# A change to a kernel

A Trainium2 kernel in Tile for eight cores. Each change is traced through the code before it is run; then its result is given, and at the end why.

## The inputs

From the reference program:

~~~python
D_MODEL = 1024
BATCH = 1
SEQ = 2048
DEPTH = 1
HEAD_DIM = 64
W_A = D_MODEL // 4
W_B = D_MODEL // 2
W_C = D_MODEL // 4
NH_A = W_A // HEAD_DIM
NH_B = W_B // HEAD_DIM
NG_C = 4
G_C = W_C // NG_C
N_HEADS_TOTAL = NH_A + NH_B + W_C // HEAD_DIM
MIX_WIDTH = W_A + W_B + W_C
IN_COLS = 2 * W_A + 3 * W_B + W_C
CHUNK = 128
SB_BLOCK = 128
POOL_WINDOWS = (2, 4, 8, 16)
D_FF = ((8 * D_MODEL // 3) + 127) // 128 * 128
CONV_WIDTH = 3
EPS = 1e-6
kernel_name = "hybrid_sgu_stickbreak_pool_convffn"
_drawn_inputs = setup_float32
def setup_float32(seed: int = 0) -> dict:
    key = jax.random.key(0)
    ks = jax.random.split(key, 16)
    f32 = jnp.float32
    def nrm(k, shape, scale):
        return jax.random.normal(k, shape, f32) * scale
    return {
        "x": nrm(ks[0], (BATCH, SEQ, D_MODEL), 1.0),
        "norm1_g": 1.0 + nrm(ks[1], (DEPTH, D_MODEL), 0.05),
        "w_in": nrm(ks[2], (DEPTH, D_MODEL, IN_COLS), D_MODEL ** -0.5),
        "sgu_norm_g": 1.0 + nrm(ks[3], (DEPTH, W_A), 0.05),
        "sgu_w": nrm(ks[4], (DEPTH, NH_A, CHUNK, CHUNK), 0.05),
        "sgu_b": 1.0 + nrm(ks[5], (DEPTH, NH_A, CHUNK), 0.05),
        "pool_w": nrm(ks[6], (DEPTH, NG_C, G_C, G_C), G_C ** -0.5),
        "pool_scale": 1.0 + nrm(ks[7], (DEPTH, W_C), 0.05),
        "mix_norm_g": 1.0 + nrm(ks[8], (DEPTH, MIX_WIDTH), 0.05),
        "w_o": nrm(ks[9], (DEPTH, MIX_WIDTH, D_MODEL), MIX_WIDTH ** -0.5),
        "norm2_g": 1.0 + nrm(ks[10], (DEPTH, D_MODEL), 0.05),
        "w_up": nrm(ks[11], (DEPTH, D_MODEL, 2 * D_FF), D_MODEL ** -0.5),
        "conv_w": nrm(ks[12], (DEPTH, CONV_WIDTH, 2 * D_FF), CONV_WIDTH ** -0.5),
        "conv_b": nrm(ks[13], (DEPTH, 2 * D_FF), 0.01),
        "w_down": nrm(ks[14], (DEPTH, D_FF, D_MODEL), D_FF ** -0.5),
        "final_g": 1.0 + nrm(ks[15], (D_MODEL,), 0.05),
    }
def setup_float32(seed=0):
    import zlib
    import numpy as np
    out = dict(_drawn_inputs(seed))
    spreads = {}
    factors = {'sgu_norm_g': 8.0, 'sgu_b': 7.794, 'pool_scale': 3.039, 'conv_b': 8.0}
    for name, (base, spread) in spreads.items():
        noise = np.random.default_rng([zlib.crc32(name.encode()), seed]).standard_normal(out[name].shape)
        drawn = base * np.exp(spread * noise) if base else spread * noise
        out[name] = __import__('jax').numpy.asarray(drawn.astype(out[name].dtype))
    for name, factor in factors.items():
        out[name] = (out[name] * factor).astype(out[name].dtype)
    return out
def setup_inputs():
    return {k: jnp.asarray(v).astype(jnp.bfloat16) for k, v in setup_float32(0).items()}
~~~

## The kernel

This version passes the check below.

~~~python
from concourse import mybir, bass
F32 = mybir.dt.float32
BF16 = mybir.dt.bfloat16
AF = mybir.ActivationFunctionType
ALU = mybir.AluOpType
AX = mybir.AxisListType
P = 128
GROUPS = [list(range(8))]
EPS = 1e-6
NF = 22
def input_shard_spec():
    return {}
def _after(tc, later, earlier, why):
    tc.add_manual_dep(
        later.ins,
        earlier.ins.name,
        mybir.DependencyInfo(mybir.DependencyClass.NoSync, mybir.DependencyReason.DATA),
        reason=why,
    )
def kernel(tc, ins, outs):
    nc = tc.nc
    mm = nc.tensor.matmul
    out = outs[0]
    x = ins["x"]
    pid_sp = nc.sync.partition_id()
    pid_v = nc.vector.partition_id()
    from contextlib import ExitStack
    with ExitStack() as es:
        const = es.enter_context(tc.sbuf_pool(name="const", bufs=1))
        wts = es.enter_context(tc.sbuf_pool(name="wts", bufs=1))
        act = es.enter_context(tc.sbuf_pool(name="act", bufs=1))
        small = es.enter_context(tc.sbuf_pool(name="small", bufs=1))
        work = es.enter_context(tc.sbuf_pool(name="work", bufs=2))
        pmm = es.enter_context(tc.psum_pool(name="pmm", bufs=2))
        attn_psum = ExitStack()
        psz = attn_psum.enter_context(tc.psum_pool(name="psz", bufs=2))
        pav = attn_psum.enter_context(tc.psum_pool(name="pav", bufs=2))
        reg = es.enter_context(tc.sbuf_pool(name="reg", bufs=1))
        es.enter_context(tc.manual_schedule(engines={mybir.EngineType.PE}))
        class Region:
            def __init__(self, at, end):
                self.at, self.end = at, end
            def tile(self, shape, dtype, name):
                n = 4 if dtype == F32 else 2
                for d in shape[1:]:
                    n *= d
                t = reg.tile(shape, dtype, name=name, offset=self.at)
                self.at += -(-n // 32) * 32
                assert self.at <= self.end, name
                return t
        SP_BYTES, ALL_BYTES, WO_BYTES = 34816, 34816 + 40960, 34816 + 40960 + 16384
        REG_BYTES = WO_BYTES + 16384
        win = Region(SP_BYTES, ALL_BYTES)
        early = Region(9216, SP_BYTES)
        def _sync(later, earlier):
            tc.add_manual_dep(
                later.ins,
                earlier.ins.name,
                mybir.DependencyInfo(mybir.DependencyClass.Sync, mybir.DependencyReason.DATA),
                reason="bulk loads keep out of the way of the exchanges",
            )
        front = ExitStack()
        front.enter_context(tc.manual_schedule(engines={mybir.EngineType.DVE, mybir.EngineType.Activation}))
        xb = [act.tile([P, 1024], BF16, name=f"x{b}") for b in range(2)]
        w_in = ins["w_in"]
        stage = Region(ALL_BYTES, WO_BYTES).tile([P, 8, 1024], BF16, name="stage")
        w_qk = win.tile([P, 8, 8, 128], BF16, name="w_qk")
        w_v = win.tile([P, 8, 512], BF16, name="w_v")
        w_a = win.tile([P, 8, 512], BF16, name="w_a")
        win.at = SP_BYTES + 34816
        w_p = win.tile([P, 8, 256], BF16, name="w_p")
        wi = w_in[0].rearrange("(k p) c -> p k c", p=P)
        send = [early.tile([P, 8, 192], BF16, name=f"send{b}") for b in range(2)]
        early.at = SP_BYTES - 5632
        hT_all = act.tile([P, 2, 8, P], BF16, name="hT", tag="hT")
        hT = [hT_all[:, b, :, :] for b in range(2)]
        rowsg = early.tile([P, P], BF16, name="rowsg")
        rows1 = early.tile([P, P], BF16, name="rows1")
        rows2 = early.tile([P, P], BF16, name="rows2")
        sguw = early.tile([P, 4, P], BF16, name="sguw")
        xh = early.tile([P, 1024], BF16, name="xh")
        hTh = act.tile([P, 8, P], BF16, name="hTh", tag="yT1")
        heat = Region(0, 9216).tile([P, 512], BF16, name="heat")
        nc.vector.memset(heat[:], 1.0)
        warm = pav.tile([P, 512], F32, name="warm", tag="av")
        def heating(n):
            for _ in range(n):
                mm(warm[:], heat[:, 0:128], heat[:], start=True, stop=True)
        heating(12)
        nc.vector.memset(rowsg[:], 0.0)
        nc.vector.memset(rows1[:], 0.0)
        nc.vector.memset(rows2[:], 0.0)
        nc.scalar.dma_start(out=rowsg[0:8, :], in_=ins["norm1_g"][0].rearrange("(k p) -> k p", p=P))
        def load_x(b):
            nc.sync.dma_start(out=xb[b][:], in_=x[0, bass.ds(pid_sp * 128 + 1024 * b, 128), :])
        load_x(0)
        for c in range(4):
            nc.sync.dma_start(out=stage[:, 2 * c:2 * c + 2, :], in_=wi[:, 2 * c:2 * c + 2, 512:1536])
            if c == 2:
                load_x(1)
        nc.gpsimd.memset(xh[:], 0.0)
        for c in range(2):
            nc.sync.dma_start(out=w_v[:, 4 * c:4 * c + 4, :], in_=wi[:, 4 * c:4 * c + 4, 1536:2048])
        for c in range(2):
            nc.sync.dma_start(out=w_a[:, 4 * c:4 * c + 4, :], in_=wi[:, 4 * c:4 * c + 4, 0:512])
        nc.sync.dma_start(out=xh[0:16, :], in_=x[0, bass.ds(((pid_sp + 15) & 15) * 128 + 112, 16), :])
        nc.sync.dma_start(out=xh[16:32, :], in_=x[0, bass.ds(pid_sp * 128 + 1008, 16), :])
        second = []
        def dma2(**kw):
            second.append(nc.sync.dma_start(**kw))
        cw = ins["conv_w"]
        dma2(out=rows1[8:16, :], in_=ins["norm2_g"][0].rearrange("(k p) -> k p", p=P))
        dma2(out=rows1[16:24, :], in_=ins["mix_norm_g"][0].rearrange("(k p) -> k p", p=P))
        dma2(out=rows1[24:28, :], in_=ins["sgu_b"][0])
        dma2(out=sguw[:], in_=ins["sgu_w"][0].rearrange("h t s -> t h s"))
        sgug = const.tile([P, 256], BF16, name="sgug")
        dma2(out=sgug[:], in_=ins["sgu_norm_g"][0].partition_broadcast(P))
        dma2(out=w_p[:], in_=wi[:, :, 2048:2304])
        pscale = const.tile([P, 256], BF16, name="pscale")
        dma2(out=pscale[:], in_=ins["pool_scale"][0].partition_broadcast(P))
        poolw = const.tile([P, 2, 64], BF16, name="poolw")
        for g in range(4):
            dma2(out=poolw[64 * (g % 2):64 * (g % 2) + 64, g // 2, :], in_=ins["pool_w"][0, g])
        dma2(out=rows1[28:72, :], in_=ins["conv_b"][0].rearrange("(k p) -> k p", p=P))
        dma2(out=rows1[72:116, :], in_=cw[0, 0].rearrange("(k p) -> k p", p=P))
        dma2(out=rows2[0:44, :], in_=cw[0, 1].rearrange("(k p) -> k p", p=P))
        dma2(out=rows2[44:88, :], in_=cw[0, 2].rearrange("(k p) -> k p", p=P))
        fing = const.tile([P, 1024], BF16, name="fing")
        dma2(out=fing[:], in_=ins["final_g"][:].partition_broadcast(P))
        wup_d = ins["w_up"][0].rearrange("(k p) c -> p k c", p=P)
        NG = 6
        w_up = []
        late = Region(SP_BYTES, ALL_BYTES)
        g2reg = Region(WO_BYTES, REG_BYTES)
        bulk = []
        def bulk_dma(out_, in_):
            d = nc.sync.dma_start(out=out_, in_=in_)
            if len(bulk) >= 2:
                _sync(d, bulk[-2])
            for g in gate:
                _sync(d, g)
            bulk.append(d)
        gate = []
        def hold(inst):
            gate[:] = [inst]
        def load_up(g):
            n = min(4, NF - 4 * g) * P
            pair = []
            for h in range(2):
                t = (wts if g < 2 else g2reg if g == 2 else late).tile([P, 8, n], BF16, name=f"wup{g}_{h}")
                for k in range(0, 8, 4):
                    bulk_dma(t[:, k:k + 4, :], wup_d[:, k:k + 4, 2816 * h + 512 * g:2816 * h + 512 * g + n])
                pair.append(t)
            w_up.append(pair)
        def select01(t, pattern, base, cm, op=ALU.is_ge, inv=0.0, src=1.0):
            nc.gpsimd.memset(t, src)
            nc.gpsimd.affine_select(out=t, in_=t, pattern=pattern, compare_op=op, fill=inv, base=base, channel_multiplier=cm)
        ident = const.tile([P, P], BF16, name="ident")
        select01(ident[:], [[1, P]], 0, -1, op=ALU.is_equal)
        shift = const.tile([P, P], BF16, name="shift")
        select01(shift[:], [[1, P]], -64, -1, op=ALU.is_equal)
        tri = const.tile([P, P], BF16, name="tri")
        select01(tri[:], [[-1, P]], 0, 1, src=-8.0)
        never = const.tile([P, P], BF16, name="never")
        select01(never[:], [[1, P]], 0, -1, op=ALU.is_gt, inv=-1e30, src=0.0)
        nhalf = const.tile([P, 8], F32, name="nhalf")
        nc.gpsimd.memset(nhalf[:], -0.5)
        idx8 = small.tile([P, 8], F32, name="idx8")
        nc.gpsimd.iota(idx8[:], pattern=[[1, 8]], base=0, channel_multiplier=0, allow_small_or_imprecise_dtypes=True)
        gv = const.tile([P, 8], F32, name="gv")
        tp = pmm.tile([P, P], BF16, name="tpv", tag="mm")
        nc.tensor.transpose(tp[:], rowsg[:], ident[:])
        nc.vector.tensor_copy(gv[:], tp[:, 0:8])
        g1 = gv[:]
        def rms_scale(src, name):
            scr = work.tile([P, 1024], BF16, name="scr", tag="scr", bufs=1)
            ss = small.tile([P, 1], F32, name=f"ss_{name}")
            nc.scalar.activation(scr[:], src, AF.Square, scale=1.0 / 32, accum_out=ss[:])
            ms = small.tile([P, 1], F32, name=f"ms_{name}")
            nc.vector.tensor_scalar(ms[:], ss[:], EPS, None, ALU.add)
            rs = small.tile([P, 1], F32, name=f"rs_{name}")
            nc.gpsimd.tensor_tensor(rs[:], ms[:], nhalf[:, 0:1], ALU.pow)
            return rs
        def transpose_scale(src, dst, g, n=P, parts=(0, 1)):
            for c in parts:
                tp = pmm.tile([P, 4, P], BF16, name="tp", tag="mm")
                for k in range(4):
                    nc.tensor.transpose(tp[:, k, :], src[:, 512 * c + P * k:512 * c + P * k + P], ident[:])
                last = nc.vector.tensor_tensor(dst[:, 4 * c:4 * c + 4, :], tp[:, :, 0:n], g[:, 4 * c:4 * c + 4].unsqueeze(2).to_broadcast([P, 4, n]), ALU.mult)
            return last
        nc.gpsimd.memset(hTh[:], 0.0)
        def scaled(src, name):
            rs = rms_scale(src[:], name)
            xn = work.tile([P, 1024], BF16, name="xn")
            nc.vector.tensor_scalar(xn[:], src[:], rs[:], None, ALU.mult)
            return xn
        recv_all = act.tile([P, 16, 192], BF16, name="recv_all", tag="recv_gT")
        recv = [recv_all[:, 8 * b:8 * b + 8, :] for b in range(2)]
        def arrange(copy, c, q):
            copy(w_qk[:, 2 * c:2 * c + 2, :, 64 * q:64 * q + 64], stage[:, 2 * c:2 * c + 2, 512 * q:512 * q + 512].rearrange("p k (h d) -> p k h d", d=64))
        def qk_part(b, k):
            if k == 0:
                qk_ps[b] = [pav.tile([P, 4, P], F32, name="psqk", tag="av") for _ in range(2)]
            for h in range(8):
                mm(qk_ps[b][h // 4][:, h % 4, :], w_qk[:, k, h, :], hT[b][:, k, :], start=(k == 0 and h % 4 == 0), stop=(k == 7), skip_group_check=True)
            if k == 7:
                nc.vector.tensor_copy(send[b][:, 0:4, 0:128], qk_ps[b][0][:])
                nc.scalar.copy(send[b][:, 4:8, 0:128], qk_ps[b][1][:])
        def v_part(b):
            v_mm(b, range(8))
            send_qkv(b)
        def v_mm(b, ks):
            if ks[0] == 0:
                v_ps[b] = pmm.tile([P, 512], F32, name="pv", tag="mm")
            for k in ks:
                mm(v_ps[b][:], hT[b][:, k, :], w_v[:, k, :], start=(k == 0), stop=(k == 7))
        def send_qkv(b):
            pv = v_ps[b]
            sent = nc.vector.tensor_copy(send[b][:, :, 128:192], pv[:].rearrange("p (h d) -> p h d", d=64))
            if b == 0:
                for d in second:
                    _sync(d, sent)
            with tc.collective(replica_groups=GROUPS, shared_outs=[recv[b]], sems=1, stream=f"qkv{b}") as cc:
                inc = cc.remote_dma_broadcast_einops(recv[b], send[b][:], remote_sem=cc.sems[0], rearrange="R P S F -> S P R F")
                cc.wait_inc(cc.sems[0], inc, acquire=[recv[b]])
        qk_ps, v_ps = [None, None], [None, None]
        xn0 = scaled(xb[0], "x0")
        heating(2)
        arrange(nc.scalar.copy, 0, 1)
        arrange(nc.vector.tensor_copy, 0, 0)
        normed = transpose_scale(xn0, hT[0], g1)
        arrange(nc.scalar.copy, 1, 1)
        arrange(nc.vector.tensor_copy, 1, 0)
        heating(4)
        for k in range(4):
            qk_part(0, k)
        arrange(nc.scalar.copy, 2, 1)
        arrange(nc.vector.tensor_copy, 2, 0)
        for k in range(4, 6):
            qk_part(0, k)
        xn1 = scaled(xb[1], "x1")
        arrange(nc.vector.tensor_copy, 3, 0)
        arrange(nc.vector.tensor_copy, 3, 1)
        transpose_scale(xn1, hT[1], g1)
        for k in range(6, 8):
            qk_part(0, k)
        breg = Region(WO_BYTES, REG_BYTES)
        ph = breg.tile([P, 256], BF16, name="ph")
        def halo_square():
            halo_rs.append(rms_scale(xh[:], "xh"))
        def halo_scale():
            xn = work.tile([P, 1024], BF16, name="xn")
            nc.vector.tensor_scalar(xn[:], xh[:], halo_rs[0][:], hmask[:], ALU.mult, ALU.mult)
            halo_rs.append(xn)
        def halo_t(c):
            transpose_scale(halo_rs[1], hTh[:, :, 0:32], g1, 32, (c,))
        halo_rs = []
        def halo_pool():
            php = pmm.tile([P, 256], F32, name="php", tag="mm")
            for k in range(8):
                mm(php[:], hTh[:, k, :], w_p[:, k, :], start=(k == 0), stop=(k == 7))
            nc.vector.tensor_copy(ph[:], php[:])
        gelus = []
        btiles = [
            {
                n: breg.tile(shape, dt, name=f"{n}{b}")
                for n, shape, dt in (
                    ("uv", [P, 512], F32), ("sqv", [P, 4, 64], F32), ("vg", [P, 256], BF16),
                    ("yac", [P, 8, 64], F32), ("pb", [P, 256], BF16), ("dT", [P, 2, P], BF16), ("yn", [P, 512], BF16),
                )
            }
            for b in range(2)
        ]
        rates = {}
        def head_rate(src, name):
            sq = work.tile([P, 8, 64], F32, name="sq", tag="scr", bufs=1)
            nc.scalar.activation(sq[:], src, AF.Square, scale=0.125)
            ss = small.tile([P, 8], F32, name=f"hs_{name}")
            nc.vector.tensor_reduce(ss[:], sq[:], AX.X, ALU.add)
            nc.vector.tensor_scalar(ss[:], ss[:], EPS, None, ALU.add)
            rates[name] = small.tile([P, 8], F32, name=f"hr_{name}")
            nc.gpsimd.tensor_tensor(rates[name][:], ss[:], nhalf[:], ALU.pow)
        def head_scale(src, dst, name):
            nc.vector.tensor_tensor(dst, src, rates[name][:].unsqueeze(2).to_broadcast([P, 8, 64]), ALU.mult)
        pas = [None, None]
        def gate_in(b, half):
            if half == 0:
                pas[b] = pmm.tile([P, 512], F32, name="pa", tag="mm")
            for k in range(4 * half, 4 * half + 4):
                mm(pas[b][:], hT[b][:, k, :], w_a[:, k, :], start=(k == 0), stop=(k == 7))
            if half == 1:
                nc.vector.tensor_copy(btiles[b]["uv"][:], pas[b][:])
        def gelu(b):
            uv = btiles[b]["uv"]
            gelus.append(nc.scalar.activation(uv[:], uv[:], AF.Gelu))
        def pool_in(b):
            pp = pmm.tile([P, 256], F32, name="pp", tag="mm")
            for k in range(8):
                mm(pp[:], hT[b][:, k, :], w_p[:, k, :], start=(k == 0), stop=(k == 7))
            nc.vector.tensor_copy(btiles[b]["pb"][:], pp[:])
        sgu_rs = []
        def sgu_square(b):
            uv, sq = btiles[b]["uv"], btiles[b]["sqv"]
            v4 = uv[:, 256:512].rearrange("p (h d) -> p h d", d=64)
            nc.vector.tensor_tensor(sq[:], v4, v4, ALU.mult)
            ss = small.tile([P, 4], F32, name=f"sgs{b}")
            nc.vector.tensor_reduce(ss[:], sq[:], AX.X, ALU.add)
            nc.vector.tensor_scalar(ss[:], ss[:], 1.0 / 64, EPS, ALU.mult, ALU.add)
            rs = small.tile([P, 4], F32, name=f"sgr{b}")
            nc.gpsimd.tensor_tensor(rs[:], ss[:], nhalf[:, 0:4], ALU.pow)
            sgu_rs.append(rs)
        def sgu_scale(b):
            uv, sq, vg = btiles[b]["uv"], btiles[b]["sqv"], btiles[b]["vg"]
            v4 = uv[:, 256:512].rearrange("p (h d) -> p h d", d=64)
            nc.vector.tensor_tensor(sq[:], v4, sgu_rs[b][:].unsqueeze(2).to_broadcast([P, 4, 64]), ALU.mult)
            nc.vector.tensor_tensor(vg[:], sq[:].rearrange("p h d -> p (h d)"), sgug[:], ALU.mult)
        def sgu_mix(b):
            bt = btiles[b]
            uv, vg, yac = bt["uv"], bt["vg"], bt["yac"]
            pss = pmm.tile([P, 4, 64], F32, name="pss", tag="mm")
            for h in range(4):
                mm(pss[:, h, :], wmT[:, h, :], vg[:, 64 * h:64 * h + 64], start=(h == 0), stop=True, skip_group_check=True)
            nc.vector.tensor_tensor(yac[:, 0:4, :], pss[:], sgub.unsqueeze(2).to_broadcast([P, 4, 64]), ALU.add)
            nc.vector.tensor_tensor(yac[:, 0:4, :], yac[:, 0:4, :], uv[:, 0:256].rearrange("p (h d) -> p h d", d=64), ALU.mult)
        def gate_rate(b):
            head_rate(btiles[b]["yac"][:], f"ac{b}")
        def gate_scale(b):
            head_scale(btiles[b]["yac"][:], btiles[b]["yn"][:].rearrange("p (h d) -> p h d", d=64), f"ac{b}")
        def sgu_out(b):
            yn = btiles[b]["yn"]
            tp = pmm.tile([P, 4, P], BF16, name="tpy", tag="mm")
            for k in range(4):
                nc.tensor.transpose(tp[:, k, :], yn[:, P * k:P * k + P], ident[:])
            for a in range(2):
                gsl = gm[:, 6 * a:6 * a + 2].unsqueeze(2).to_broadcast([P, 2, P])
                nc.vector.tensor_tensor(yT[b][:, 6 * a:6 * a + 2, :], tp[:, 2 * a:2 * a + 2, :], gsl, ALU.mult)
        def pool_mix(b):
            bt = btiles[b]
            pb, dT = bt["pb"], bt["dT"]
            for q in range(2):
                pd = pmm.tile([P, 2, P], F32, name="pd", tag="mm")
                mm(pd[:], pb[:, P * q:P * q + P], band[b][:, 2 * q:2 * q + 2, :], start=True, stop=False)
                mm(pd[:, :, 0:16], ph[:, P * q:P * q + P], hband[b][:, 2 * q:2 * q + 2, :], start=False, stop=True)
                nc.vector.tensor_copy(dT[0:64, q, :], pd[0:64, 0, :])
                nc.vector.tensor_copy(dT[64:128, q, :], pd[64:128, 1, :])
        def pool_out(b):
            dT, yac = btiles[b]["dT"], btiles[b]["yac"]
            pc = pmm.tile([P, 2, P], F32, name="pc", tag="mm")
            for q in range(2):
                mm(pc[:, q, :], dT[:, q, :], pw[:, q, :], start=(q == 0), stop=True, skip_group_check=True)
            nc.vector.tensor_copy(yac[:, 4:8, :], pc[:].rearrange("p q (h d) -> p (q h) d", d=64))
        spp = [Region(0, 9216), Region(9216, SP_BYTES)]
        q2 = [None, None]
        sp = {}
        barrier = []
        yb_recv = [act.tile([P, 8, 64], BF16, name=f"ybr{b}") for b in range(2)]
        def phase(insts_prev, inst):
            for p_ in insts_prev:
                _after(tc, inst, p_, "activation table order")
        shifted = []
        areg = Region(SP_BYTES, ALL_BYTES)
        acc = {}
        def attn_prep(b):
            t = act.tile([P, 1024], BF16, name=f"q2_{b}", tag=f"qx{b}")
            for c in range(2):
                ps = psz.tile([P, 512], F32, name="psq", tag="z") if b == 0 else pmm.tile([P, 512], F32, name="psq", tag="mm")
                shifted.append(mm(ps[:], shift[:], recv[b][:, 4 * c:4 * c + 4, 0:128], start=True, stop=True))
                copy = nc.vector.tensor_copy if c == 0 else nc.scalar.copy
                copy(t[:, 512 * c:512 * c + 512], ps[:])
            for i in range(8 * b + 7, 8 * b - 1, -1):
                lo = 128 * i - 1024 * b
                a = areg.tile([P, 1024 - lo], BF16, name=f"acc{i}")
                nc.sync.dma_start(out=a[64:128, :], in_=t[64:128, lo:1024])
                nc.gpsimd.memset(a[0:64, 0:128], 0.0)
                acc[b, i] = a[:]
            if b == 1:
                a = areg.tile([P, 8, 1024], BF16, name="accs")
                nc.sync.dma_start(out=a[64:128, :, :], in_=t[64:128, :].unsqueeze(1).to_broadcast([64, 8, 1024]))
                for i in range(8):
                    acc[b, i] = a[:, i, :]
            q2[b] = t
        def kmat(i):
            return recv[i // 8][:, i % 8, 0:128]
        def chunks(lo):
            return [(max(lo, 512 * c), 512 * c + 512) for c in range(2) if 512 * c + 512 > lo]
        def attn_soft(b, i):
            lo = max(0, 128 * i - 1024 * b)
            ps = psz.tile([P, 1024], F32, name="z1", tag="z")
            for a, e in chunks(lo):
                mm(ps[:, a:e], kmat(i), q2[b][:, a:e], start=True, stop=True, skip_group_check=True)
            if i >= 8 * b:
                mm(ps[:, lo:lo + 128], ident[:], never[:], start=False, stop=True, skip_group_check=True)
            t = spp[b].tile([P, 1024 - lo], BF16, name=f"sp{b}_{i}")
            last = nc.scalar.activation(t[:], ps[:, lo:1024], AF.Softplus, scale=0.125)
            sp[b, i] = t
            if i > 0:
                sums.append((b, i, t, 1024 - lo))
            phase(barrier, last)
            softs.append(last)
        def add_sums(b, i, t, w):
            fold = work.tile([64, 1024], BF16, name="fold", bufs=2)
            nxt = acc[b, i - 1][0:64, -w:]
            nc.gpsimd.tensor_copy(fold[:, 0:w], t[64:128, :])
            if i == 8 * b + 7:
                nc.vector.tensor_tensor(nxt, fold[:, 0:w], t[0:64, :], ALU.add)
            else:
                nc.vector.tensor_tensor(fold[:, 0:w], fold[:, 0:w], t[0:64, :], ALU.add)
                nc.vector.tensor_tensor(nxt, acc[b, i][0:64, :], fold[:, 0:w], ALU.add)
        softs, exps = [], []
        def scores(b, i):
            lo = max(0, 128 * i - 1024 * b)
            s = sp[b, i]
            ps = psz.tile([P, 1024], F32, name="z2", tag="z")
            for a, e in chunks(lo):
                mm(ps[:, a:e], kmat(i), acc[b, i][:, a - lo:e - lo], start=True, stop=False, skip_group_check=True)
            if i >= 8 * b:
                mm(ps[:, lo:lo + 128], ident[:], never[:], start=False, stop=False, skip_group_check=True)
            for a, e in chunks(lo):
                mm(ps[:, a:e], tri[:], s[:, a - lo:e - lo], start=False, stop=True, skip_group_check=True)
            att = work.tile([P, 1024], BF16, name="att", bufs=3)
            ex = nc.scalar.activation(att[:, lo:1024], ps[:, lo:1024], AF.Exp, scale=0.125)
            phase(barrier, ex)
            exps.append(ex)
            return att
        av = [None, None]
        def values(b, i, att):
            if i == 8 * b + 7:
                av[b] = pav.tile([P, 8, 64], F32, name="av", tag="av")
            lo = max(0, 128 * i - 1024 * b)
            for j in range(7, lo // 128 - 1, -1):
                mm(av[b][:, j, :], att[:, 128 * j:128 * j + 128], recv[i // 8][:, i % 8, 128:192], start=(i == 8 * b + 7 and j == 7), stop=(i == 0), skip_group_check=True)
        def send_y(b):
            ysend = work.tile([P, 8, 64], BF16, name="ybs", tag="th")
            head_scale(av[b][:], ysend[:], f"b{b}")
            with tc.collective(replica_groups=GROUPS, shared_outs=[yb_recv[b]], sems=1, stream=f"y{b}") as cc:
                inc = cc.remote_dma_broadcast_einops(yb_recv[b], ysend[:], remote_sem=cc.sems[0], rearrange="R P S F -> S P R F")
                cc.wait_inc(cc.sems[0], inc, acquire=[yb_recv[b]])
        x2 = [None, None]
        halo = [act.tile([P, 9, 16], BF16, name=f"halo{b}") for b in range(2)]
        nc.gpsimd.memset(halo[0][:, 0, :], 0.0)
        def mix_t(b):
            tp = pmm.tile([P, 4, P], BF16, name="tpb", tag="mm")
            yb = yb_recv[b].rearrange("p h d -> p (h d)")
            for k in range(4):
                arrived = nc.tensor.transpose(tp[:, k, :], yb[:, P * k:P * k + P], ident[:])
            nc.vector.tensor_tensor(yT[b][:, 2:6, :], tp[:], gm[:, 2:6].unsqueeze(2).to_broadcast([P, 4, P]), ALU.mult)
            x2[b] = act.tile([P, 1024], F32, name=f"x2_{b}", tag=f"qx{b}")
            hold(arrived)
        def mix_o(b, c):
            po = pmm.tile([P, 512], F32, name="po", tag="mm")
            order = (0, 1, 6, 7, 2, 3, 4, 5)
            for n, k in enumerate(order):
                mm(po[:], yT[b][:, k, :], w_o[:, k, 512 * c:512 * c + 512], start=(n == 0), stop=(n == 7))
            nc.vector.tensor_tensor(x2[b][:, 512 * c:512 * c + 512], po[:], xb[b][:, 512 * c:512 * c + 512], ALU.add)
        mixed = [None, None]
        def mix_rate(b):
            rates[f"m{b}"] = rms_scale(x2[b][:], f"m{b}")
        def mix_scale(b):
            mixed[b] = work.tile([P, 1024], BF16, name="xn")
            nc.vector.tensor_scalar(mixed[b][:], x2[b][:], rates[f"m{b}"][:], None, ALU.mult)
        def mix_norm(b):
            transpose_scale(mixed[b], h2T[b][:, :, 2:130], g2)
            hs = small.tile([P, 8, 2], BF16, name=f"hs{b}")
            nc.vector.tensor_copy(hs[:], h2T[b][:, :, 128:130])
            if b == 1:
                nc.vector.tensor_copy(halo[1][:, 0, :], halo[0][:, 8, :])
            dst = halo[b][:, 1:9, :]
            with tc.collective(replica_groups=GROUPS, shared_outs=[dst], sems=1, stream=f"halo{b}") as cc:
                inc = cc.remote_dma_broadcast_einops(dst, hs[:].rearrange("p k c -> p (k c)"), remote_sem=cc.sems[0], repeat="R p f -> S p R f")
                cc.wait_inc(cc.sems[0], inc, acquire=[dst])
            nc.vector.tensor_copy(h2T[b][:, :, 0:2], halo[b][:, bass.ds(pid_v, 1), :].rearrange("p o (k c) -> p (o k) c", c=2))
        gT = [None]
        ffn_last = [None]
        silus = []
        def ffn(g, halves):
            if gT[0] is None:
                gT[0] = act.tile([P, NF, 2, P], BF16, name="gT", tag="recv_gT")
            hs = slice(halves[0], halves[-1] + 1)
            nh = len(halves)
            for j0 in range(4 * g, min(4 * g + 4, NF), 2):
                zc = [work.tile([P, 2, 2, P], BF16, name=f"zc{h}") for h in range(2)]
                for j in (j0, j0 + 1):
                    jj = j - 4 * g
                    for h in range(2):
                        pu = pff.tile([P, 2, 130], F32, name="pu", tag="pu")
                        for k in range(8):
                            ffn_last[0] = mm(pu[:, 0:nh, :], w_up[g][h][:, k, P * jj:P * jj + P], h2T_all[:, hs, k, :], start=(k == 0), stop=(k == 7), skip_group_check=True)
                        w0, w1, w2, bb = conv_scalars(h, j)
                        t1 = work.tile([P, 2, P], F32, name="t1", bufs=3)[:, 0:nh]
                        nc.scalar.activation(t1, pu[:, 0:nh, 2:130], AF.Identity, scale=w2, bias=bb)
                        nc.vector.scalar_tensor_tensor(t1, pu[:, 0:nh, 1:129], w1, t1, ALU.mult, ALU.add)
                        nc.vector.scalar_tensor_tensor(zc[h][:, j - j0, 0:nh], pu[:, 0:nh, 0:128], w0, t1, ALU.mult, ALU.add)
                th = work.tile([P, 2, 2, P], BF16, name="th", tag="th")
                phase(exps, nc.scalar.activation(th[:, :, 0:nh], zc[0][:, :, 0:nh], AF.Silu))
                nc.vector.tensor_tensor(gT[0][:, j0:j0 + 2, hs], th[:, :, 0:nh], zc[1][:, :, 0:nh], ALU.mult)
        ereg = Region(SP_BYTES, ALL_BYTES)
        def down(b):
            every = ereg.tile([P, 8, 1024], BF16, name=f"every{b}")
            x3 = x2[b]
            for c in range(2):
                pd = pmm.tile([P, 512], F32, name="pdn", tag="mm")
                for j in range(NF):
                    mm(pd[:], gT[0][:, j, b, :], w_dn[min(j // 7, 2)][:, j - 7 * min(j // 7, 2), 512 * c:512 * c + 512], start=(j == 0), stop=(j == NF - 1))
                nc.vector.tensor_tensor(x3[:, 512 * c:512 * c + 512], pd[:], x2[b][:, 512 * c:512 * c + 512], ALU.add)
            rs = rms_scale(x3[:], f"f{b}")
            o = work.tile([P, 1024], BF16, name="o", tag="scr", bufs=1)
            nc.vector.scalar_tensor_tensor(o[:], x3[:], rs[:], fing[:], ALU.mult, ALU.mult)
            with tc.collective(replica_groups=GROUPS, shared_outs=[every[:]], sems=1, stream=f"out{b}") as cc:
                inc = cc.remote_dma_broadcast_einops(every[:], o[:], remote_sem=cc.sems[0], repeat="R p f -> S p R f")
                cc.wait_inc(cc.sems[0], inc, acquire=[every[:]])
            nc.sync.dma_start(out=out[0, 1024 * b:1024 * b + 1024, :].rearrange("(r p) f -> p r f", p=P), in_=every[:])
        pos = const.tile([P, 4, 16], F32, name="pos")
        setup = nc.gpsimd.iota(pos[:], pattern=[[0, 4], [1, 16]], base=1, channel_multiplier=0, allow_small_or_imprecise_dtypes=True)
        _after(tc, setup, normed, "activations first")
        pidf = const.tile([P, 1], F32, name="pidf")
        nc.vector.tensor_copy(pidf[:], idx8[:, bass.ds(pid_v, 1)])
        pid128 = small.tile([P, 1], F32, name="pid128")
        _after(tc, nc.vector.tensor_scalar(pid128[:], pidf[:], 128.0, None, ALU.mult), normed, "activations first")
        hmask = const.tile([P, 1], F32, name="hmask")
        hm = small.tile([P, 1], F32, name="hm")
        _after(tc, nc.gpsimd.memset(hm[:], 1.0), normed, "activations first")
        nc.gpsimd.affine_select(out=hm[:], in_=hm[:], pattern=[[0, 1]], compare_op=ALU.is_ge, fill=0.0, base=-16, channel_multiplier=1)
        nc.vector.tensor_tensor(hmask[:], hm[:], pidf[:], ALU.max)
        nc.vector.tensor_scalar(hmask[:], hmask[:], 1.0, None, ALU.min)
        band = [win.tile([P, 4, P], BF16, name=f"band{b}") for b in range(2)]
        hband = [breg.tile([P, 4, 16], BF16, name=f"hband{b}") for b in range(2)]
        b01 = early.tile([P, 4, P], BF16, name="b01")
        h01 = [early.tile([P, 4, 16], BF16, name=f"h01_{b}") for b in range(2)]
        invc = early.tile([P, 4, 16], F32, name="invc")
        tmpb = early.tile([P, 4, 16], F32, name="tmpb")
        WINDOWS = (2, 4, 8, 16)
        _after(tc, nc.gpsimd.memset(b01[:], 1.0), normed, "activations first")
        nc.gpsimd.affine_select(out=b01[:], in_=b01[:], pattern=[[0, 4], [1, P]], compare_op=ALU.is_ge, fill=0.0, base=0, channel_multiplier=-1)
        for b in range(2):
            select01(h01[b][:], [[0, 4], [0, 16]], 15 + 16 * b, -1)
        for g, w in enumerate(WINDOWS):
            nc.gpsimd.affine_select(out=b01[:, g, :], in_=b01[:, g, :], pattern=[[-1, P]], compare_op=ALU.is_ge, fill=0.0, base=w - 1, channel_multiplier=1)
            for b in range(2):
                nc.gpsimd.affine_select(out=h01[b][:, g, :], in_=h01[b][:, g, :], pattern=[[-1, 16]], compare_op=ALU.is_ge, fill=0.0, base=w - 17 - 16 * b, channel_multiplier=1)
            nc.vector.tensor_scalar(invc[:, g, :], pos[:, g, :], pid128[:], float(w), ALU.add, ALU.min)
        nc.vector.reciprocal(invc[:], invc[:])
        nc.vector.tensor_tensor(tmpb[:], b01[:, :, 0:16], invc[:], ALU.mult)
        def bands():
            for g, w in enumerate(WINDOWS):
                nc.vector.scalar_tensor_tensor(band[1][:, g, :], b01[:, g, :], 1.0 / w, ident[:], ALU.mult, ALU.subtract)
                nc.vector.tensor_scalar(hband[1][:, g, :], h01[1][:, g, :], 1.0 / w, None, ALU.mult)
            nc.vector.tensor_copy(band[0][:], band[1][:])
            nc.vector.tensor_tensor(band[0][:, :, 0:16], tmpb[:], ident[:, 0:16].unsqueeze(1).to_broadcast([P, 4, 16]), ALU.subtract)
            nc.vector.tensor_tensor(hband[0][:], h01[0][:], invc[:], ALU.mult)
        pw = const.tile([P, 2, P], BF16, name="pw")
        nc.gpsimd.memset(pw[:], 0.0)
        def pool_weights():
            for g in range(4):
                a, q = 64 * (g % 2), g // 2
                nc.vector.tensor_tensor(pw[a:a + 64, q, a:a + 64], poolw[a:a + 64, q, :], pscale[a:a + 64, 64 * g:64 * g + 64], ALU.mult)
        v_part(0)
        halo_square()
        table = small.tile([P, 1], F32, name="table")
        nc.scalar.activation(table[:], nhalf[:, 0:1], AF.Softplus)
        bands()
        halo_scale()
        for k in range(8):
            qk_part(1, k)
        attn_prep(0)
        sums = []
        def settle(n):
            while len(sums) > n:
                add_sums(*sums.pop(0))
        ahead = {
            6: [lambda: v_mm(1, range(0, 4))],
            5: [lambda: v_mm(1, range(4, 8)), lambda: send_qkv(1)],
            2: [pool_weights],
            1: [lambda: attn_prep(1)],
        }
        for i in range(7, -1, -1):
            attn_soft(0, i)
            for fn in ahead.get(i, ()):
                fn()
            settle(2)
        vec = const.tile([P, 256], F32, name="vec")
        wmT = const.tile([P, 4, P], BF16, name="wmT")
        def vectors():
            for i, r in enumerate((rows1, rows2)):
                tp = pmm.tile([P, P], BF16, name="tpv", tag="mm")
                nc.tensor.transpose(tp[:], r[:], ident[:])
                nc.vector.tensor_copy(vec[:, P * i:P * i + P], tp[:])
        def gates():
            tp = pmm.tile([P, 4, P], BF16, name="tpw", tag="mm")
            for h in range(4):
                nc.tensor.transpose(tp[:, h, :], sguw[:, h, :], ident[:])
            nc.vector.tensor_copy(wmT[:], tp[:])
            nc.gpsimd.affine_select(out=wmT[:], in_=wmT[:], pattern=[[0, 4], [1, P]], compare_op=ALU.is_ge, fill=0.0, base=0, channel_multiplier=-1)
        fill = {
            12: [lambda: floor(0)],
            11: [vectors],
            10: [gates],
            8: [lambda: floor(1)],
            7: [lambda: gate_in(0, 0)],
            6: [lambda: gate_in(0, 1)],
            5: [lambda: gate_in(1, 0)],
            4: [lambda: gate_in(1, 1)],
        }
        def floor(b):
            k = recv[b][0:64, :, 0:128]
            nc.vector.tensor_scalar(k, k, 0.0, -8.0, ALU.mult, ALU.add)
        for i in range(15, -1, -1):
            attn_soft(1, i)
            for fn in fill.get(i, ()):
                fn()
            settle(4)
        gelu(0)
        gelu(1)
        phase(softs, gelus[0])
        phase(softs, gelus[1])
        _after(tc, nc.scalar.activation(table[:], nhalf[:, 0:1], AF.Exp), gelus[1], "activation table order")
        pool_in(0)
        pool_in(1)
        halo_t(0)
        halo_t(1)
        g2, gm = vec[:, 8:16], vec[:, 16:24]
        sgub = vec[:, 24:28]
        def conv_scalars(h, j):
            f = 22 * h + j
            return vec[:, 72 + f:73 + f], vec[:, 128 + f:129 + f], vec[:, 172 + f:173 + f], vec[:, 28 + f:29 + f]
        barrier = list(gelus)
        hold(shifted[2])
        for g in range(2):
            load_up(g)
        w_o = Region(ALL_BYTES, WO_BYTES).tile([P, 8, 1024], BF16, name="w_o")
        for k in range(0, 8, 2):
            bulk_dma(w_o[:, k:k + 2, :], ins["w_o"][0].rearrange("(k p) c -> p k c", p=P)[:, k:k + 2, :])
        fill = {
            (0, 7): [halo_pool, lambda: settle(3)],
            (0, 6): [lambda: sgu_square(0), lambda: settle(2)],
            (0, 5): [lambda: pool_mix(0), lambda: sgu_square(1)],
            (0, 4): [lambda: pool_mix(1), lambda: settle(1)],
            (0, 3): [lambda: sgu_scale(0), lambda: settle(0)],
            (0, 2): [lambda: pool_out(0), lambda: sgu_scale(1)],
            (0, 1): [lambda: pool_out(1)],
            (1, 15): [lambda: head_rate(av[0][:], "b0")],
            (1, 14): [lambda: sgu_mix(0), lambda: sgu_mix(1)],
            (1, 13): [lambda: gate_rate(0)],
            (1, 12): [lambda: send_y(0), lambda: gate_rate(1)],
            (1, 11): [lambda: gate_scale(0)],
            (1, 10): [lambda: sgu_out(0), lambda: gate_scale(1)],
            (1, 9): [lambda: sgu_out(1)],
            (1, 7): [lambda: mix_t(0)],
            (1, 6): [lambda: mix_o(0, 0)],
            (1, 5): [lambda: mix_o(0, 1)],
            (1, 4): [lambda: mix_rate(0)],
            (1, 3): [lambda: mix_scale(0)],
            (1, 2): [lambda: mix_norm(0)],
        }
        yT = [act.tile([P, 8, P], BF16, name=f"yT{b}", tag=f"yT{b}") for b in range(2)]
        h2T_all = act.tile([P, 2, 8, 130], BF16, name="h2T", tag="hT")
        h2T = [h2T_all[:, b, :, :] for b in range(2)]
        behind = None
        for b in range(2):
            for i in range(8 * b + 7, -1, -1):
                att = scores(b, i)
                if behind:
                    values(*behind)
                for fn in fill.get((b, i), ()):
                    fn()
                behind = (b, i, att)
        values(*behind)
        head_rate(av[1][:], "b1")
        front.close()
        send_y(1)
        load_up(2)
        attn_psum.close()
        pff = es.enter_context(tc.psum_pool(name="pff", bufs=6, reuse_waits="tile"))
        ffn(0, (0,))
        ffn(1, (0,))
        mix_t(1)
        mix_o(1, 0)
        mix_o(1, 1)
        for g in range(3, NG):
            load_up(g)
        wdn_d = ins["w_down"][0].rearrange("(k p) c -> p k c", p=P)
        dreg = Region(0, SP_BYTES)
        w_dn = []
        for c in (0, 7):
            w_dn.append(dreg.tile([P, 7, 1024], BF16, name=f"wdn{c}"))
            for k in (0, 2, 4):
                n = 3 if k == 4 else 2
                bulk_dma(w_dn[-1][:, k:k + n, :], wdn_d[:, c + k:c + k + n, :])
        w_dn.append(Region(ALL_BYTES, WO_BYTES).tile([P, 8, 1024], BF16, name="wdn14"))
        for k in range(0, 8, 2):
            bulk_dma(w_dn[-1][:, k:k + 2, :], wdn_d[:, 14 + k:16 + k, :])
        mix_rate(1)
        mix_scale(1)
        ffn(2, (0,))
        mix_norm(1)
        for g in range(3):
            ffn(g, (1,))
        for g in range(3, NG):
            ffn(g, (0, 1))
        down(0)
        down(1)
~~~

## The check

Each version is built for the chip and then run in the instruction-level simulator with its race detector on. The run must end, and the outputs must be finite and agree with the reference within bounds. A version can fail by a data race, a semaphore race, a deadlock, NaN or inf, wrong values, a read of memory that it has not written, or a refusal by the build. The simulator fills memory that was never written with NaN and refuses most reads of bytes that still belong to an earlier tile. Tile gives a tile its slot at its first write; tiles of one tag take their slots in the order in which the code first writes them, while other ready work may be reordered; a deadlock over slots is found when the kernel is built. The race detector takes semaphore waits and drains, with what follows from them, as order. Queue order serves between TensorE's matmuls and transposes, except in the row-tile case below; on another engine it does not order a compute instruction's write after an earlier compute instruction's read, whatever the distance. It also counts as data races, when nothing orders them, two engines on one PSUM bank and 32-partition quadrant, reads included; two matmuls from different row tiles of one tiling mode into one bank and quadrant; and two Pool instructions in which different Q7 cores both read or both write the same 16 partitions, the cores being counted from each operand's start partition. A wait on an engine's compute instruction covers its earlier compute instructions. Most reads of SBUF or PSUM bytes last written under another tensor's name are refused, padding included.

## Change 1, to the kernel above

~~~diff
--- before.py
+++ after.py
@@ -203,9 +203,9 @@
                 qk_ps[b] = [pav.tile([P, 4, P], F32, name="psqk", tag="av") for _ in range(2)]
             for h in range(8):
                 mm(qk_ps[b][h // 4][:, h % 4, :], w_qk[:, k, h, :], hT[b][:, k, :], start=(k == 0 and h % 4 == 0), stop=(k == 7), skip_group_check=True)
-            if k == 7:
-                nc.vector.tensor_copy(send[b][:, 0:4, 0:128], qk_ps[b][0][:])
-                nc.scalar.copy(send[b][:, 4:8, 0:128], qk_ps[b][1][:])
+        def qk_out(b):
+            nc.vector.tensor_copy(send[b][:, 0:4, 0:128], qk_ps[b][0][:])
+            nc.scalar.copy(send[b][:, 4:8, 0:128], qk_ps[b][1][:])
         def v_part(b):
             v_mm(b, range(8))
             send_qkv(b)
@@ -244,6 +244,7 @@
         transpose_scale(xn1, hT[1], g1)
         for k in range(6, 8):
             qk_part(0, k)
+        qk_out(0)
         breg = Region(WO_BYTES, REG_BYTES)
         ph = breg.tile([P, 256], BF16, name="ph")
         def halo_square():
@@ -285,7 +286,7 @@
         pas = [None, None]
         def gate_in(b, half):
             if half == 0:
-                pas[b] = pmm.tile([P, 512], F32, name="pa", tag="mm")
+                pas[b] = pav.tile([P, 512], F32, name="pa", tag="av")
             for k in range(4 * half, 4 * half + 4):
                 mm(pas[b][:], hT[b][:, k, :], w_a[:, k, :], start=(k == 0), stop=(k == 7))
             if half == 1:
@@ -400,7 +401,8 @@
         def add_sums(b, i, t, w):
             fold = work.tile([64, 1024], BF16, name="fold", bufs=2)
             nxt = acc[b, i - 1][0:64, -w:]
-            nc.gpsimd.tensor_copy(fold[:, 0:w], t[64:128, :])
+            copy = nc.vector.tensor_copy if b == 1 and i < 5 else nc.gpsimd.tensor_copy
+            copy(fold[:, 0:w], t[64:128, :])
             if i == 8 * b + 7:
                 nc.vector.tensor_tensor(nxt, fold[:, 0:w], t[0:64, :], ALU.add)
             else:
@@ -468,31 +470,39 @@
             with tc.collective(replica_groups=GROUPS, shared_outs=[dst], sems=1, stream=f"halo{b}") as cc:
                 inc = cc.remote_dma_broadcast_einops(dst, hs[:].rearrange("p k c -> p (k c)"), remote_sem=cc.sems[0], repeat="R p f -> S p R f")
                 cc.wait_inc(cc.sems[0], inc, acquire=[dst])
+        def halo_in(b):
             nc.vector.tensor_copy(h2T[b][:, :, 0:2], halo[b][:, bass.ds(pid_v, 1), :].rearrange("p o (k c) -> p (o k) c", c=2))
         gT = [None]
         ffn_last = [None]
         silus = []
-        def ffn(g, halves):
+        pending = []
+        def finish():
+            while pending:
+                j0, hs, nh, zc = pending.pop(0)
+                th = work.tile([P, 2, 2, P], BF16, name="th", tag="th")
+                phase(exps, nc.scalar.activation(th[:, :, 0:nh], zc[0][:, :, 0:nh], AF.Silu))
+                nc.vector.tensor_tensor(gT[0][:, j0:j0 + 2, hs], th[:, :, 0:nh], zc[1][:, :, 0:nh], ALU.mult)
+        def ffn(u, halves):
             if gT[0] is None:
                 gT[0] = act.tile([P, NF, 2, P], BF16, name="gT", tag="recv_gT")
             hs = slice(halves[0], halves[-1] + 1)
             nh = len(halves)
-            for j0 in range(4 * g, min(4 * g + 4, NF), 2):
-                zc = [work.tile([P, 2, 2, P], BF16, name=f"zc{h}") for h in range(2)]
-                for j in (j0, j0 + 1):
-                    jj = j - 4 * g
-                    for h in range(2):
-                        pu = pff.tile([P, 2, 130], F32, name="pu", tag="pu")
-                        for k in range(8):
-                            ffn_last[0] = mm(pu[:, 0:nh, :], w_up[g][h][:, k, P * jj:P * jj + P], h2T_all[:, hs, k, :], start=(k == 0), stop=(k == 7), skip_group_check=True)
-                        w0, w1, w2, bb = conv_scalars(h, j)
-                        t1 = work.tile([P, 2, P], F32, name="t1", bufs=3)[:, 0:nh]
-                        nc.scalar.activation(t1, pu[:, 0:nh, 2:130], AF.Identity, scale=w2, bias=bb)
-                        nc.vector.scalar_tensor_tensor(t1, pu[:, 0:nh, 1:129], w1, t1, ALU.mult, ALU.add)
-                        nc.vector.scalar_tensor_tensor(zc[h][:, j - j0, 0:nh], pu[:, 0:nh, 0:128], w0, t1, ALU.mult, ALU.add)
-                th = work.tile([P, 2, 2, P], BF16, name="th", tag="th")
-                phase(exps, nc.scalar.activation(th[:, :, 0:nh], zc[0][:, :, 0:nh], AF.Silu))
-                nc.vector.tensor_tensor(gT[0][:, j0:j0 + 2, hs], th[:, :, 0:nh], zc[1][:, :, 0:nh], ALU.mult)
+            g, j0 = u // 2, 2 * u
+            zc = [work.tile([P, 2, 2, P], BF16, name=f"zc{h}") for h in range(2)]
+            for j in (j0, j0 + 1):
+                jj = j - 4 * g
+                for h in range(2):
+                    pu = pff.tile([P, 2, 130], F32, name="pu", tag="pu")
+                    for k in range(8):
+                        ffn_last[0] = mm(pu[:, 0:nh, :], w_up[g][h][:, k, P * jj:P * jj + P], h2T_all[:, hs, k, :], start=(k == 0), stop=(k == 7), skip_group_check=True)
+                    w0, w1, w2, bb = conv_scalars(h, j)
+                    t1 = work.tile([P, 2, P], F32, name="t1", bufs=3)[:, 0:nh]
+                    nc.scalar.activation(t1, pu[:, 0:nh, 2:130], AF.Identity, scale=w2, bias=bb)
+                    nc.vector.scalar_tensor_tensor(t1, pu[:, 0:nh, 1:129], w1, t1, ALU.mult, ALU.add)
+                    nc.vector.scalar_tensor_tensor(zc[h][:, j - j0, 0:nh], pu[:, 0:nh, 0:128], w0, t1, ALU.mult, ALU.add)
+                if j == j0:
+                    finish()
+            pending.append((j0, hs, nh, zc))
         ereg = Region(SP_BYTES, ALL_BYTES)
         def down(b):
             every = ereg.tile([P, 8, 1024], BF16, name=f"every{b}")
@@ -562,6 +572,8 @@
         for k in range(8):
             qk_part(1, k)
         attn_prep(0)
+        qk_out(1)
+        gate_in(0, 0)
         sums = []
         def settle(n):
             while len(sums) > n:
@@ -577,6 +589,7 @@
             for fn in ahead.get(i, ()):
                 fn()
             settle(2)
+        gate_in(0, 1)
         vec = const.tile([P, 256], F32, name="vec")
         wmT = const.tile([P, 4, P], BF16, name="wmT")
         def vectors():
@@ -595,10 +608,8 @@
             11: [vectors],
             10: [gates],
             8: [lambda: floor(1)],
-            7: [lambda: gate_in(0, 0)],
-            6: [lambda: gate_in(0, 1)],
-            5: [lambda: gate_in(1, 0)],
-            4: [lambda: gate_in(1, 1)],
+            6: [lambda: gate_in(1, 0)],
+            3: [lambda: gate_in(1, 1)],
         }
         def floor(b):
             k = recv[b][0:64, :, 0:128]
@@ -650,6 +661,7 @@
             (1, 4): [lambda: mix_rate(0)],
             (1, 3): [lambda: mix_scale(0)],
             (1, 2): [lambda: mix_norm(0)],
+            (1, 0): [lambda: halo_in(0)],
         }
         yT = [act.tile([P, 8, P], BF16, name=f"yT{b}", tag=f"yT{b}") for b in range(2)]
         h2T_all = act.tile([P, 2, 8, 130], BF16, name="h2T", tag="hT")
@@ -665,17 +677,33 @@
                 behind = (b, i, att)
         values(*behind)
         head_rate(av[1][:], "b1")
-        front.close()
-        send_y(1)
+        held = Region(0, 9216).tile([P, 8, 64], F32, name="held")
+        nc.vector.tensor_copy(held[:], av[1][:])
+        av[1] = held
         load_up(2)
         attn_psum.close()
         pff = es.enter_context(tc.psum_pool(name="pff", bufs=6, reuse_waits="tile"))
         ffn(0, (0,))
+        send_y(1)
         ffn(1, (0,))
+        ffn(2, (0,))
         mix_t(1)
+        ffn(3, (0,))
         mix_o(1, 0)
         mix_o(1, 1)
-        for g in range(3, NG):
+        load_up(3)
+        mix_rate(1)
+        ffn(4, (0,))
+        mix_scale(1)
+        ffn(5, (0,))
+        mix_norm(1)
+        for u in (6, 7):
+            ffn(u, (0,))
+        finish()
+        halo_in(1)
+        ffn(0, (1,))
+        hold(ffn_last[0])
+        for g in range(4, NG):
             load_up(g)
         wdn_d = ins["w_down"][0].rearrange("(k p) c -> p k c", p=P)
         dreg = Region(0, SP_BYTES)
@@ -688,13 +716,11 @@
         w_dn.append(Region(ALL_BYTES, WO_BYTES).tile([P, 8, 1024], BF16, name="wdn14"))
         for k in range(0, 8, 2):
             bulk_dma(w_dn[-1][:, k:k + 2, :], wdn_d[:, 14 + k:16 + k, :])
-        mix_rate(1)
-        mix_scale(1)
-        ffn(2, (0,))
-        mix_norm(1)
-        for g in range(3):
-            ffn(g, (1,))
-        for g in range(3, NG):
-            ffn(g, (0, 1))
+        for u in range(1, 8):
+            ffn(u, (1,))
+        for u in range(8, 11):
+            ffn(u, (0, 1))
+        finish()
         down(0)
         down(1)
+        front.close()
~~~

### Trace

1. Hunks in order.
   - `qk_part` loses its k == 7 copies; `qk_out(b)` holds them. It is called for b=0 after the k loop and for b=1 after `attn_prep(0)`.
   - `gate_in` takes its PSUM from `pav` tag `av`, not `pmm` tag `mm`. Block 0's halves move to before and after the block-0 softplus loop; block 1's move to trips 6 and 3.
   - `add_sums`: the fold copy goes to VectorE for b=1, i<5.
   - `mix_norm` is split; `halo_in` is called at (1,0) and after unit 7.
   - `ffn` works per unit u (two j), with the Silu and product deferred through `pending` and `finish`.
   - `held` (SBUF, offset 0, 2048 bytes) replaces `av[1]`; `send_y(1)`, `load_up`, the mix steps and the ffn calls are reordered.
   - `front.close()` moves to the end, so VectorE and ScalarE keep written order throughout.

2. Tag `av`, two slots. First writers in order: `warm`, two `psqk` for b=0, two for b=1, `pa` 0, `pa` 1, `av` 0, `av` 1. Can `pa` 0 wait on something behind it? `qk_part(1,0)` fills both slots after `qk_out(0)`. `attn_prep(0)` then uses `psz` and waits on recv[0], which `v_part(0)` sent. `qk_out(1)` empties both slots before `gate_in(0,0)` on every engine's list. `pa` 0 is freed by the uv copy in `gate_in(0, 1)`, before trip 6 of block 1 opens `pa` 1. `pa` 1 is freed at trip 3, before `values(0,7)` opens `av` 0. Each release precedes the next need. Banks: pmm 2 + psz 2×2 + pav 2 = 8; `pa` is 512 fp32, exactly one bank.

3. Does the split gate accumulation lose its sum? `start=(k == 0)` clears the bits in its own bank only. Between the halves come v_mm, psq and z1, all in other slots. PSUM on the Trainium skill says a first_mm clears one 2 KiB bank, so the partial sum survives.

4. Does `send_qkv(1)` read an incomplete send[1]? It runs in `ahead[5]`, after `qk_out(1)` has written 0:128 of all eight rows on VectorE and ScalarE; 128:192 comes from its own copy. Complete.

5. Fixed region overlap: w_a lies at SP_BYTES + 24576..32768. `areg` puts acc b=0 at 0..9216, acc b=1 at 9216..18432 and accs at 18432..34816, so accs lies over w_a. The accs DMA in `attn_prep(1)`, traced before the last w_a readers, must therefore wait until `gate_in(1,1)` has read w_a. Who else touches accs first? `add_sums(1,8)` writes `acc[1,7]`. Running `settle(4)`: two entries, (0,2) and (0,1), are left from block 0. Trip 13 pops (0,2), 12 pops (0,1), 11 pops (1,15), and trip i pops (1,i+4). So trip 4 pops (1,8).

6. Previously `gate_in(1,1)` ran in trip 4's fill, before that settle; now it runs in trip 3, after it. Is there a cycle? VectorE, in written order, stops at add_sums(1,8) until w_a is released. The release needs the PE to pass `attn_soft(1,3)` and do four matmuls. That z1 needs recv[0] (floored at trip 12), q2[1], and a psz slot freed by Softplus on ScalarE. sp1_3 lies at 26624..28672 (i=15..8 take 9216 bytes from 9216, then 2048 each). send ends at 15360 and rowsg begins at 29184, so no earlier tile holds it. `pa` 1 already has its slot. No step of that path needs VectorE past the blocked add, so the PE reaches `gate_in(1,1)`, w_a is released, the DMA and the add go on, and the uv copy follows. This is a stall, not a cycle. The band tiles and w_p sit above 34816, outside accs.

7. `copy(fold[:, 0:w], t[64:128, :])` on VectorE: one SBUF input, bf16, start partition 64 to 0, quadrant aligned. The two-input adds after it read fold at 0 with t at 0, or acc at 0 with fold at 0, one quadrant. These copies fall in settles inside the scores loop, where sp1_4..1 are still live. Legal.

8. `halo_in(0)` at (1,0): h2T[0][:, :, 0:2] is written before `ffn(0,(0,))`. It reads halo[0], acquired by the wait in `mix_norm(0)`; slot 0 was zeroed. `mix_norm(1)` copies slot 8 of halo[0], also after that wait. `halo_in(1)` precedes `ffn(0,(1,))`, the first read of columns 0:2 of half 1. No column is read unwritten.

9. ffn pipeline by hand. u=0 writes zc slot 0 and goes pending. u=1 does four j0-side instructions per engine into slot 1, then finish(u=0) reads slot 0 into th, then j0+1. u=2 needs slot 0, and its last reader is already behind it. Two slots suffice. `finish` carries its own j0, hs, nh, so the change from (1,) to (0,1) at u=8 uses the right slices. Coverage: half 0 units 0..7, half 1 units 0..7, both for 8..10; the last `finish()` precedes `down`. gT gets all 22 j in both halves. g = u//2 and jj = j − 4g give 0..3, matching the four-column groups.

10. Weights: w_up entries 0..3 exist before u=6 and 4, 5 before u=8; each list append stays in order. late: 16384 + 16384 + 8192 = 40960 bytes, exactly the region. `hold(ffn_last[0])` makes the later loads wait on the last matmul of `ffn(0,(1,))`, which depends on none of them. w_dn at 0 waits for held's reader in `send_y(1)`, already traced.

11. `held`: 8×64×4 = 2048 bytes over sp0 tiles, whose readers (scores, sums) are all earlier. The copy fills it entirely; `head_scale` then reads it under the same name. The ScalarE Square and the VectorE copy of the same bank are ordered: the reduce, ahead of the copy on VectorE, waits for the Square. After that av is free, and pff's six banks take psz and pav.

12. Does full in-order VectorE/ScalarE block a collective? Order: held copy, unit 0, `send_y(1)` scale, units 1 and 2, `mix_t(1)` wait, unit 3, `mix_o`, `mix_rate`, unit 4, `mix_scale`, unit 5, `mix_norm(1)`, units 6 and 7, `halo_in(1)`. Every receive follows its own send on every core, and all cores run the same order. ysend shares tag th with the Silu tiles: ysend is first written before the first th (finish in u=1), as traced. `phase(exps, …)` names only earlier activations. Closing `attn_psum` while `front` is open leaves the printed slot releases unchanged.

13. Weighed: the riskiest new access is the accs write in trip 4 ahead of the last w_a read. It closes because nothing between there and `gate_in(1, 1)` on the PE needs the stalled VectorE. No race, unwritten read or wrong index was found; what remains is the builder's handling of that stall. The forecast is a pass.

Verdict before the run: it passes the check (chance of passing: 80 in 100).

### Result

The version passed the check.

## Why change 1 passed

A near version deadlocked:

~~~text
concourse.bass_interp.DeadlockException: Deadlock detected!
Core 0, ins I-1393, BassTilePoolBoundary (release boundary of pool pav) from kernel.py::681 deadlocked waiting for instruction I-1454, InstTensorTensor from kernel.py::285 to complete in instruction I-1393
Core 0, ins I-1393, BassTilePoolBoundary (release boundary of pool pav) from kernel.py::681 deadlocked waiting for instruction I-2953, BassTileRelease from test.py::541 to start in instruction I-1393
[cut]
~~~

From that version to this one:

~~~diff
--- before.py
+++ after.py
@@ -287,5 +287,5 @@
         def gate_in(b, half):
             if half == 0:
-                pas[b] = pmm.tile([P, 512], F32, name="pa", tag="mm")
+                pas[b] = pav.tile([P, 512], F32, name="pa", tag="av")
             for k in range(4 * half, 4 * half + 4):
                 mm(pas[b][:], hT[b][:, k, :], w_a[:, k, :], start=(k == 0), stop=(k == 7))
@@ -678,4 +678,7 @@
         values(*behind)
         head_rate(av[1][:], "b1")
+        held = Region(0, 9216).tile([P, 8, 64], F32, name="held")
+        nc.vector.tensor_copy(held[:], av[1][:])
+        av[1] = held
         load_up(2)
         attn_psum.close()
~~~

The place where this order could most easily have broken is the PSUM handover: `attn_psum.close()` must free `pav` before `pff` takes its six banks (two of `pav`, four of `psz`). `front.close()` now stands at the end, so VectorE keeps its written order, and `send_y(1)` now follows `ffn(0, (0,))`. `send_y(1)` calls `head_scale(av[b][:], ysend[:], f"b{b}")` with b = 1. If `av[1]` were still the PSUM tile, the release boundary would wait for that multiply, the multiply would stand on VectorE behind unit 0's `scalar_tensor_tensor`, and those need `pu` in `pff`, which needs the boundary.

The line that keeps it right is `nc.vector.tensor_copy(held[:], av[1][:])` followed by `av[1] = held`: the last PSUM reader is then ahead of `attn_psum.close()`, and `send_y(1)` reads SBUF.

The near version lacks those lines. Its message names the boundary of `pav` waiting for an `InstTensorTensor` and for a tile release; the hunks above put `def gate_in` on its line 287 and `attn_psum.close()` on its line 681, so the reported line 285 is the `tensor_tensor` of `head_scale`. The rule comes from the message and the code: a pool's release boundary waits for every accessor of its tiles. The other differing hunk, `pa` in `pmm` or `pav`, does not appear in the message.

On a chip. No chip run of this version is shown, and a pass in the simulator leaves that open.

The trace in hindsight. The forecast was right. Step 11 decided it: the copy fills `held`, "After that av is free", and `pff` takes the banks of `psz` and `pav`. Step 12 dismissed the close under an open `front` in one sentence without following the old `av[1]` reader, so the trace did not say why `held` is needed; step 13 ranked the accs write riskiest instead.

False: step 9, "four j0-side instructions per engine". For j0 the code gives VectorE 4 `scalar_tensor_tensor`, ScalarE 2 activations and the PE 16 matmuls; the slot argument stands.

The result settles step 13's doubt about the stall of `add_sums(1,8)` behind w_a: it is no cycle.

To carry over. When a consumer of a PSUM tile is moved past the close of its pool while its engine keeps written order, check that the last reader of every tile in that pool comes ahead of the close and of the work in the pool that takes over the banks.
